# A change to a kernel

A Trainium2 kernel in raw Bass. Each change is traced through the code before it is run; then its result is given, and at the end why.

## The inputs

From the reference program:

~~~python
D_MODEL = 1024
BATCH = 1
SEQ = 256
DEPTH = 2
GRID_W = 64
CTX_LEN = 256
N_MIXERS = 2
N_A = (DEPTH + 1) // 2
N_B = DEPTH // 2
D_MIX = D_MODEL
CHUNK = 128
CM_GROUPS = 8
CM_GROUP_DIM = D_MIX // CM_GROUPS
SSM_GROUP = 16
SSM_GROUPS = D_MIX // SSM_GROUP
SSM_STATE = 64
PEER_HEADS = 8
PEER_KEYS = 128
PEER_EXPERTS = PEER_KEYS * PEER_KEYS
PEER_TOPK = 16
PEER_DKEY = 512
PEER_DHALF = PEER_DKEY // 2
PEER_BLOCK = 128
N_MOD = 6
EPS = 1e-6
CHUNK_2 = 64
QBLOCK = 128
N_A_2 = DEPTH // 2
N_B_2 = DEPTH - N_A_2
FOX_HEADS = 16
FOX_HEAD_DIM = 64
FOX_WIDTH = FOX_HEADS * FOX_HEAD_DIM
MLA_HEADS = 16
MLA_NOPE = 128
MLA_ROPE = 64
MLA_V = 128
KV_LORA = 256
Q_LORA = 768
ROPE_THETA = 10000.0
D_FF = 2816
CONV_W = 3
_drawn_inputs = setup_inputs
def setup_inputs(seed=0):
    out = dict(first_inputs(seed))
    for name, value in second_inputs(seed + 1).items():
        if name != "x":
            out[name + "_2"] = value
    return out
def setup_inputs(seed=0):
    import zlib
    import numpy as np
    out = dict(_drawn_inputs(seed))
    spreads = {}
    factors = {'ctx': 8.0,
     'c_ctx': 8.0,
     'ada_b': 2.832,
     'norm1_g': 7.885,
     'norm2_g': 8.0,
     'final_g': 2.759,
     'cm_ln_g': 8.0,
     'cm_ln_b': 8.0,
     'cm_b_s': 8.0,
     'ssm_lam_re': 8.0,
     'ssm_lam_im': 3.269,
     'ssm_log_step': 4.484,
     'ssm_b_re': 4.671,
     'ssm_b_im': 4.797,
     'ssm_c_re': 4.796,
     'ssm_c_im': 4.724,
     'peer_w_q': 3.276,
     'peer_keys': 3.295,
     'peer_u': 3.658,
     'peer_v': 3.252,
     'fox_norm_2': 8.0,
     'kv_in_norm_2': 8.0,
     'kv_norm_2': 8.0,
     'mla_norm_2': 8.0,
     'q_norm_2': 8.0,
     'ffn_norm_2': 4.926,
     'ffn_conv_b_2': 8.0,
     'final_norm_2': 2.839}
    for name, (base, spread) in spreads.items():
        noise = np.random.default_rng([zlib.crc32(name.encode()), seed]).standard_normal(out[name].shape)
        drawn = base * np.exp(spread * noise) if base else spread * noise
        out[name] = __import__('jax').numpy.asarray(drawn.astype(out[name].dtype))
    for name, factor in factors.items():
        out[name] = (out[name] * factor).astype(out[name].dtype)
    return out
~~~

## The kernel

This version passes the check below. Parts that the changes do not touch are left out, as marked.

~~~python
import math
from contextlib import ExitStack
import numpy as np
import concourse.bass as bass
from concourse import mybir
ALU = mybir.AluOpType
ACT = mybir.ActivationFunctionType
F32 = mybir.dt.float32
U32 = mybir.dt.uint32
F22 = mybir.dt.float32r
HIGH = 0xFFFFF000
AX_X = mybir.AxisListType.X
ds = bass.ds
P = 128
D = 1024
KT = D // P
SEQ = 256
TOK = 2 * SEQ
# ... lines 19 to 21 left out
GRID_W = 64
BLK = 2048
COLS = BLK // KT
SLOTS = 4
HEADS, KEYS, TOPK, DHALF = 8, 128, 16, 256
EXPERTS = KEYS * KEYS
RING = 8
GROUPS, GDIM, STATE = 64, 16, 64
# ... lines 30 to 32 left out
CG = 8
FOX_H, FOX_D = 16, 64
# ... lines 35 to 46 left out
C_ID, C_TRI, C_FOX, C_MLA, C_COS, C_SIN, C_IOTA = 0, 128, 512, 896, 1280, 1536, 1792
# ... lines 48 to 50 left out
    def __init__(self, sem, credit=0):
        self.sem, self.total, self.credit = sem, credit, credit
    def plan(self, n):
        base = self.total
        self.total += n
        return base
class Chain:
    def __init__(self, sem):
        self.sem, self.n, self.it, self.per = sem, 0, None, 0
    def link(self, eng, ins):
        self.n += 1
        ins.then_inc(self.sem, 1)
        eng.wait_ge(self.sem, self.n if self.it is None else self.it * self.per + self.n)
# ... lines 64 to 70 left out
    def __init__(self, sync=None, pe=None, act=None, dve=None, pool=None):
        self.sync, self.pe, self.act, self.dve, self.pool = sync, pe, act, dve, pool
def program(nc, t):
    with ExitStack() as ctx:
# ... lines 75 to 86 left out
        HT = sb("HT", [P, KT, TOK])
        W = sb("W", [P, SLOTS, BLK])
        CON = sb("CON", [P, C_ALL])
        SM = sb("SM", [P, 512])
        with nc.sbuf_tensor("AR", [P, 30208], F32) as whole_arena:
# ... lines 92 to 97 left out
        PS = ctx.enter_context(nc.psum_tensor("PS", [P, 8, 512], F32))
# ... lines 99 to 103 left out
        lag_scr = dram("lag_scr", [GDIM, GROUPS // CG, 2 * T8, CG * GDIM])
# ... lines 105 to 115 left out
        IDENT = CON[:, C_ID:C_ID + P]
# ... lines 117 to 121 left out
        w_full = [sem(f"w_full{s}") for s in range(SLOTS)]
        w_used = [sem(f"w_used{s}") for s in range(SLOTS)]
        uses = [0] * SLOTS
        sums_taken = Signal(sem("sums_taken"), 64)
        x_ready = Signal(sem("x_ready"))
# ... lines 127 to 130 left out
        n_turned = Signal(sem("n_turned"))
        n_ht = Signal(sem("n_ht"))
# ... lines 133 to 136 left out
        v, a, g, pe, sp = nc.vector, nc.scalar, nc.gpsimd, nc.tensor, nc.sync
# ... lines 138 to 142 left out
        def load(slot, n, src, cols=BLK):
            sp.wait_ge(w_used[slot], n + 1)
            sp.dma_start(W[:, slot, 0:cols], src).then_inc(w_full[slot], 16)
# ... lines 146 to 154 left out
        def norm(src, tbs, gain=None, mod=None, dst=None, width=D, junk=None, out_ht=True, ht_off=0, grow=None, keep=False,
                 singly=False, to_ht=True):
# ... lines 157 to 325 left out
        def add_gated(gate_of, ntb, tmp, cols=COLS):
# ... lines 327 to 341 left out
        CTX_TB, X_TB = (2, 3), (0, 1)
        FILL = 24320
        SHIFT, SCALE, NGAIN = (view(FILL + i * D, D) for i in range(3))
# ... lines 345 to 348 left out
        G2C, G2X = view(22272, D), view(23296, D)
# ... lines 350 to 354 left out
        def drain(gen):
            for _ in gen:
                pass
        def use(slot):
            uses[slot] += 1
            return uses[slot] - 1
        ada_saved = Signal(sem("ada_saved"), 2)
# ... lines 362 to 366 left out
        class Rows:
            def __init__(self, n):
# ... lines 369 to 376 left out
            def load(self, j):
                load(self.slot_of[j], self.n[j], t["ada_w"][self.layer * 24 + self.grp * 8 + j])
# ... lines 379 to 396 left out
            def add_bias(self):
                v.wait_ge(bias_in.sem, 96 if self.n_th >= 4 else 64)
                if self.n_th >= 4:
                    v.wait_ge(mod_stored.sem, 64 * (self.n_th - 3))
                v.wait_ge(w_used[self.slot_of[7]], self.n[7] + 2)
                v.tensor_tensor(self.stage.rearrange("p (a e) -> p a e", a=2), PS[0:ADA_LANES, self.bank, :].rearrange("p (a e) -> p a e", a=2),
                                self.bias, ALU.add).then_inc(self.saved.sem, 1)
            def store(self):
                a.wait_ge(self.saved.sem, self.kept + 1)
                if self.stored:
                    a.wait_ge(mod_stored.sem, self.stored)
                to = mod_scr[self.layer, :, self.grp * 2 * D:(self.grp + 1) * 2 * D].rearrange("w (j c e) -> w j c e", j=8, c=4)
# ... lines 409 to 422 stand in the diff
                rows_ = mod_scr[self.layer, self.who, first:first + 2 * D]
                eng.dma_start(AR[:, FILL:FILL + 2 * D], row(rows_)).then_inc(self.rows_in.sem, 16)
                eng.dma_start(NGAIN, row(t["norm2_g" if self.which else "norm1_g"][self.layer])).then_inc(self.rows_in.sem, 16)
            def stats(self, which=(0, 1)):
                yield from until("act", self.row0)
                for i in which:
                    tb = self.tbs[i]
                    a.wait_ge(*self.ready[i])
                    a.activation(H[:, tb, :], XA[:, tb, :], ACT.Square, accum_out=SUMSQ[:, i:i + 1]).then_inc(n_sumsq.sem, 1)
                    yield from until("act", self.row0 + i + 1)
            def roots(self, which=(0, 1)):
                yield from until("act", self.row0 + 7)
                for i in which:
                    a.wait_ge(n_var.sem, self.va + i + 1)
                    a.activation(STD[:, i:i + 1], VAR[:, i:i + 1], ACT.Sqrt).then_inc(n_std.sem, 1)
            def turned(self, which=(0, 1)):
                for b in range(2 * which[0], 2 * which[-1] + 2):
                    yield from until("act", self.row0 + 19 + 2 * b)
                    i, q = divmod(b, 2)
# ... lines 442 to 458 stand in the diff
                    v.wait_ge(n_std.sem, self.sd + i + 1)
                    dve.link(v, v.reciprocal(RSTD[:, i:i + 1], STD[:, i:i + 1]))
                    dve.link(v, v.scalar_tensor_tensor(H[:, tb, :], XA[:, tb, :], RSTD[:, i:i + 1], SCALE, ALU.mult, ALU.mult))
                    yield from until("dve", self.row0 + 11 + 2 * i)
                    v.tensor_tensor(H[:, tb, :], H[:, tb, :], SHIFT, ALU.add).then_inc(n_h.sem, 1)
            def pe(self, which=(0, 1)):
                for b in range(2 * which[0], 2 * which[-1] + 2):
# ... lines 466 to 472 stand in the diff
                    mm.then_inc(n_turned.sem, 1)
        sum_done, var_done, v_done, mix_done, mixed, added = (Signal(sem("cm_" + n)) for n in ("sum", "var", "v", "spatial", "mixed", "added"))
        class Mixer:
            MEAN, NMEAN, VARV, STDV, RV = (SM[:, 24 + 4 * i:28 + 4 * i] for i in range(5))
            IN, OUT = 1.8, 2.0
            def __init__(self, tbs, banks, ht_at, row0=0, ln=None):
# ... lines 479 to 635 left out
            def dve_out(self, b):
# ... lines 637 to 640 left out
                cols = slice(b * COLS, (b + 1) * COLS)
# ... lines 642 to 649 left out
        NCH = GROUPS // CG
        A8R = SM[:, 64:192].rearrange("p (r g) -> p r g", r=2)
        A8S = SM[:, 192:320].rearrange("p (r g) -> p r g", r=2)
        class Matrices:
            def __init__(self):
# ... lines 655 to 684 left out
            N_K = T8 * 16
            def load(self, eng):
                for dst, name in ((self.LR[:, 0], "ssm_lr"), (self.LI[:, 0], "ssm_li"), (self.LOGS[:, 0], "ssm_ls"), (self.BR, "ssm_br"),
                                  (self.BI, "ssm_bi"), (self.CR, "ssm_cr"), (self.CI, "ssm_ci")):
                    eng.dma_start(dst, t[name]).then_inc(self.par_in, 16)
# ... lines 690 to 698 left out
            def act_turned(self, c, half):
                a.wait_ge(self.mt_sums, 2 * c + half + 1)
# ... lines 701 to 711 stand in the diff
                a.wait_ge(self.mout_done, c + 1)
# ... lines 713 to 733 stand in the diff
                    for r in range(2):
                        mm = pe.matmul(PS[:, 4, i * 2 * GDIM:(i + 1) * 2 * GDIM], MIN[:, r, i, :], CST[:, r, i, :],
                                       start=(r == 0), stop=(r == 1))
                mm.then_inc(self.k_sums, 1)
            @staticmethod
            def link(ins):
                dve.link(v, ins)
# ... lines 741 to 812 left out
            def dve(self):
# ... lines 814 to 821 left out
                for c in range(NCH):
                    MIN, CST, MOUT = self.MIN[c % 2], self.CST[c % 2], self.MOUT[c % 2]
# ... lines 824 to 827 left out
                    for d in range(2):
                        half, cols = slice(d * STATE, (d + 1) * STATE), slice(d * GDIM, (d + 1) * GDIM)
# ... lines 830 to 850 left out
        u_used, v_used = Signal(sem("u_used")), Signal(sem("v_used"), RING)
        key_in = [sem(f"key_in{s}") for s in range(2)]
        q_saved, q_sums = Signal(sem("q_saved"), 2), Signal(sem("q_sums"))
        s_sums, s_saved = Signal(sem("s_sums")), Signal(sem("s_saved"))
        ids_ready, top_shift, exp_done = Signal(sem("ids_ready")), Signal(sem("top_shift")), Signal(sem("exp_done"))
# ... lines 856 to 861 left out
        qw_full, qw_used = ([sem(f"query_{n}{p}") for p in range(3)] for n in ("full", "used"))
        class Peer:
            UV = view(0, RING, 2 * D)
            KEY = view(16384, 2, 4, KEYS)
            QT = view(17408, 4, 2 * P)
            S = view(18432, 2, 2, KEYS)
# ... lines 868 to 870 left out
            HP = P // 2
# ... lines 872 to 882 left out
            ACTV = SM[:, 308:340].rearrange("p (t k) -> p t k", t=2)
            GELU = SM[:, 372:404].rearrange("p (t k) -> p t k", t=2)
# ... lines 885 to 892 stand in the diff
                self.rb = ring_use[0]
# ... lines 894 to 902 stand in the diff
                self.gd, self.wr, self.dr = gelu_done.plan(self.rows), w_ready.plan(self.rows), diag_ready.plan(self.rows)
# ... lines 904 to 907 left out
            def first_tb(self, s):
                return self.streams[s // HEADS][0][0]
            def load_key(self, s):
                if s > 1:
                    sp.wait_ge(s_sums.sem, self.sm + s - 1)
                elif self.sm:
                    sp.wait_ge(s_sums.sem, self.sm)
                sp.dma_start(self.KEY[:, s % 2], t["peer_keys"][self.layer, :, s % HEADS].rearrange("p a b k -> p (a b) k")
# ... lines 916 to 922 stand in the diff
                    sp.wait_ge(qw_used[p], 2 * n - 1 + half)
# ... lines 924 to 936 stand in the diff
                        self.load_query(s, half)
                for s in range(2):
                    self.load_key(s)
                sp.wait_ge(n_h.sem, norm2d.h_at)
# ... lines 941 to 952 left out
                for s in range(self.heads - 3, self.heads):
                    for half in range(2):
                        sp.wait_ge(*self.query_used(s, half))
            def sync(self, fill):
                for s in range(3):
# ... lines 958 to 963 stand in the diff
                        next(fill, None)
                        if s + 3 < self.heads:
                            if i == 1:
                                self.load_key(s + 3)
                            if i in (self.Q_ROWS // 2 + 2, self.Q_ROWS + 1):
# ... lines 969 to 974 stand in the diff
                    if j % 2 == 0:
                        pe.wait_ge(*self.query_full(s, j // 2))
                    pe.wait_ge(q_saved.sem, self.qs + 4 * s + j - 1)
                    weights = self.query_weights(s, j // 2)
# ... lines 979 to 984 left out
            def scores(self, s):
                pe.wait_ge(key_in[s % 2], (self.kb + s // 2 + 1) * 16)
                pe.wait_ge(q_saved.sem, self.qs + 4 * s + 4)
                if self.sv + s:
                    pe.wait_ge(s_saved.sem, self.sv + s)
                for j in range(2):
                    for half in range(2):
                        for c in range(2):
                            mm = pe.matmul(PS[:, 2, (2 * j + half) * KEYS:(2 * j + half + 1) * KEYS],
# ... lines 994 to 1006 stand in the diff
                    s, i = divmod(r, 2 * TOPK)
                    now["pe"] = r
                    if i == 0 and s + 2 < self.heads:
                        if (s + 2) % HEADS == 0:
                            pe.wait_ge(sums_taken.sem, self.ht_at[(s + 2) // HEADS])
# ... lines 1012 to 1030 left out
                drain(fill)
            def save_query(self, s, j):
                if j % 2:
# ... lines 1034 to 1059 stand in the diff
                    for k in range(TOPK):
                        r = u * TOPK + k
# ... lines 1062 to 1104 left out
                yield
            def choose(self, u):
# ... lines 1107 to 1113 stand in the diff
                dve.link(v, v.tensor_tensor(self.CAND.rearrange("p (a b) -> p a b", a=TOPK),
                                            TV[:, 0, :].unsqueeze(2).to_broadcast([P, TOPK, TOPK]),
# ... lines 1116 to 1139 left out
            def add_rows(self, u):
# ... lines 1141 to 1146 left out
                for i in range(2):
                    for c in range(2):
                        out, here, cols = slice(i * self.HP, (i + 1) * self.HP), slice(c * self.HP, (c + 1) * self.HP), slice(c * 512, (c + 1) * 512)
                        one = v.tensor_tensor(self.YG[out, cols], PS[here, 4 + (u % 2) * 2 + i, :], gate[here, cols], ALU.mult)
                dve.link(v, one)
                v.tensor_tensor(XA[:, tb, :], XA[:, tb, :], self.YG, ALU.add).then_inc(y_taken.sem, 1)
# ... lines 1153 to 1161 stand in the diff
                self.gates(0)
                for u in range(self.units):
                    if u % (2 * HEADS) == 0:
                        v.wait_ge(n_h.sem, self.streams[u // (2 * HEADS)][2])
# ... lines 1166 to 1195 left out
        class Ends:
            GAINS = [view(FILL + i * D, D) for i in range(2)]
            JUNK = view(FILL + 2 * D, D)
            def __init__(self, row0):
                self.row0 = row0
                self.xr = x_ready.total - 2
                self.ss, self.va, self.sd, self.hh = n_sumsq.plan(4), n_var.plan(4), n_std.plan(4), n_h.plan(4)
                self.tu, self.ht = n_turned.plan(4), n_ht.plan(4)
            def load(self):
                for one, gain in zip(self.GAINS, (t["final_g"], t["fox_norm"])):
                    sp.dma_start(one, row(gain)).then_inc(ends_in, 16)
# ... lines 1207 to 1364 left out
            def act_turned(self, c):
                a.wait_ge(ut_sums.sem, self.us + c + 1)
                if c and self.who:
                    a.wait_ge(v_sums.sem, self.vs + c)
                a.copy(self.ut(c), PS[:, self.turn_banks[c % len(self.turn_banks)], 0:CG * XB].rearrange("p (g k) -> p g k", g=CG)
                       ).then_inc(ut_saved.sem, 1)
# ... lines 1371 to 1397 left out
            def dve(self):
                for c in range(NCH):
                    yield from until("dve", self.chunk_row + c * self.CHUNK + 8)
                    self.dve_backward(c)
# ... lines 1402 to 1408 left out
            def __init__(self, states, row0):
                self.states, self.row0 = states, row0
                self.si = step_in.plan(16)
            def load(self):
                sp.dma_start(AR[:, FILL + 4352:FILL + 4608], step_scr).then_inc(step_in.sem, 16)
# ... lines 1414 to 1432 left out
            def __init__(self, row0):
                self.row0 = row0
# ... lines 1435 to 1471 left out
        G1X, TMP, SG = view(27392, D), view(28416, 2, COLS), view(28928, 2, COLS)
        in_sums, scan, placed = sem("ssm_in_sums"), sem("ssm_scan"), sem("ssm_placed")
        slo_in, dt_in = ([sem(f"ssm_{n}{u}") for u in range(3)] for n in ("slo_in", "lags_in"))
        y_sums, y_saved, yt_sums, sg_done = (sem("ssm_" + n) for n in ("y_sums", "y_saved", "y_turned", "sigmoid"))
# ... lines 1476 to 1491 left out
            def act_keep(self, c):
                a.wait_ge(state_sums, c + 1)
                if c >= 2:
                    a.wait_ge(v_sums.sem, self.vs + c - 1)
                a.copy(STATES_T[c % 2], PS[:, self.SUM_BANKS[c % 2], :].rearrange("p (i x) -> p i x", i=2)).then_inc(state_kept, 1)
# ... lines 1497 to 1541 left out
        class Outputs:
            NW, N_D, STEPS = 8, T8 * 16, 4
            def __init__(self, states):
                self.states = states
                self.n_out = [use(s) for _ in range(2) for s in range(4)]
                self.st = sums_taken.plan(NCH + 2 * self.NW)
                self.si = step_in.plan(16)
                self.gi = gate_in.plan(16)
# ... lines 1550 to 1613 left out
            def pe_turn(self, c):
                pe.wait_ge(y_saved, c + 1)
                if c >= 2:
                    pe.wait_ge(sums_taken.sem, self.st + c - 1)
                for s in range(T8):
                    mm = pe.transpose(PS[:, 4 + c % 2, s * XB:(s + 1) * XB], YC[c % 2][:, s, :], IDENT[0:XB, 0:XB])
                mm.then_inc(yt_sums, 1)
# ... lines 1621 to 1626 left out
            def sums(self, n, tb):
                return PS[:, self.bank(n, tb), tb * COLS:(tb + 1) * COLS]
            def pe_project(self):
                pe.wait_ge(sums_taken.sem, self.st + NCH)
                last = [(n, tb) for tb in range(2) for n in range(self.NW - 2, self.NW)]
                for n, tb in [(n, tb) for n in range(self.NW - 2) for tb in range(2)] + last:
# ... lines 1633 to 1639 left out
                    if tb:
                        mm.then_inc(w_used[s], 1)
                    elif n == self.NW - 1:
                        mm.then_inc(in_sums, 1)
            def act_project(self):
                for n in range(1, self.NW - 2, 2):
# ... lines 1646 to 1659 stand in the diff
                dve.link(v, v.tensor_tensor(x, self.sums(n - 1, tb), SG[:, tb, :], ALU.mult))
                dve.link(v, v.tensor_tensor(x, x, G1X[:, cols], ALU.mult))
# ... lines 1662 to 1674 left out
        prep = Matrices()
        bs_in = sem("cm_bias_in")
        cond_in, cond_done, con_in, ctx_in, x_in = (sem(n) for n in ("cond_in", "cond_done", "consts_in", "ctx_in", "x_in"))
        ada = [Rows(n) for n in range(6)]
        norm1c = Norm(0, 0, CTX_TB, (0, 1), (ctx_in, 16))
# ... lines 1680 to 1686 stand in the diff
        mixx = Mixer(X_TB, (3,), norm1x.ht_at, row0=26)
# ... lines 1688 to 1694 stand in the diff
        statec = States(CTX_TB, (3,), (3,), (3,), [CTX_SLM], [CTX_UC], [CTX_UCG], lambda c: CTX_UT,
                        lambda c: [(16 * i, 16 * i + 16, CTX_V[i][:, :, :, c * CG:(c + 1) * CG]) for i in range(2)],
# ... lines 1697 to 1700 left out
        normd = Norm(1, 0, X_TB, (4, 5), [(x_ready.sem, x1_ready + 1), (x_ready.sem, x1_ready + 2)])
        statex = XStates(X_TB, (0, 1, 2, 3), (2, 3), (0, 1), X_SLM, X_UC, X_UCG, lambda c: UTL[:, c * CG:(c + 1) * CG, :],
# ... lines 1703 to 1711 stand in the diff
            sp.wait_ge(mod_stored.sem, 384)
            sp.dma_start(XA[:, 0:2, :], t["x"].rearrange("(t p) d -> p t d", p=P)).then_inc(x_in, 16)
            sp.wait_ge(prep.k_out, NCH * prep.N_K)
            sp.dma_start(H[:, 0:2, :], t["pos"].rearrange("(t p) d -> p t d", p=P)).then_inc(x_in, 16)
            sp.wait_ge(n_h.sem, norm2c.h_at)
# ... lines 1717 to 1805 left out
        def first_sync():
# ... lines 1807 to 1842 left out
            for b in range(1, 4):
                mixc.load_out(b)
                for at in (2 * b + 4, 2 * b + 5):
                    ada[4 + at // 8].load(at % 8)
# ... lines 1847 to 1852 stand in the diff
            sp.wait_ge(x_ready.sem, x1_ready + 2)
            sp.dma_start(SM[:, 64:64 + 4 * GROUPS], step_scr).then_inc(step_in.sem, 16)
# ... lines 1855 to 1880 left out
        def first_pe():
# ... lines 1882 to 1893 left out
            drain(mixc.pe_turn())
            drain(ada[4].pe(blocks=range(2, 4)))
            prep.pe(5)
            drain(ada[4].pe(blocks=range(4, 6)))
            for b in range(4):
# ... lines 1899 to 1911 stand in the diff
            peer0.pe(fill_pe(), rest_of_matrices)
# ... lines 1913 to 1925 left out
            for c in range(1, NCH):
                outs.pe_out(c)
# ... lines 1928 to 1935 stand in the diff
            a.activation(CS, SM[:, 24:24 + 2 * KT].rearrange("p (k c) -> p k c", c=2), ACT.Silu).then_inc(cond_done, 1)
            prep.act_functions()
            drain(norm1c.stats())
            drain(norm1c.roots())
# ... lines 1940 to 1942 left out
            def matrices(c):
                for half in range(2):
                    prep.act_turned(c, half)
                prep.act_store(c)
# ... lines 1947 to 1966 left out
            matrices(5)
            for b in range(4):
# ... lines 1969 to 1981 stand in the diff
            a.wait_ge(prep.mout_out, 7 * 16)
            peer0.act(fill_act(), rest_of_matrices, first_block_norm())
            drain(normd.turned((0,)))
            drain(normd.stats((1,)))
# ... lines 1986 to 2002 left out
            for c in range(1, NCH):
                if c == 2:
                    outs.act_place(1, 0)
                if c == 3:
                    for q in range(1, 4):
                        outs.act_place(1, q)
                outs.act_save(c)
# ... lines 2010 to 2021 stand in the diff
                v.memset(PS[:, bank, :], 0.0).then_inc(ada_saved.sem, 1)
            prep.dve_arguments()
            drain(norm1c.variances())
# ... lines 2025 to 2027 left out
            matrices = prep.dve()
# ... lines 2029 to 2043 left out
            drain(mixc.dve_mix())
# ... lines 2045 to 2063 stand in the diff
                statex.dve_backward(c)
            def backward_of(j):
                if j % 7 == 0:
                    statex.dve_backward(NCH // 2 + j // 7 - 1)
# ... lines 2068 to 2077 stand in the diff
            g.dma_start(BS, t["cm_bs"]).then_inc(bs_in, 16)
            g.dma_start(CTX_LN, row(t["cm_ln"])).then_inc(bs_in, 16)
# ... lines 2080 to 2084 left out
            g.wait_ge(sums_taken.sem, mixc.tk + 16)
            norm2c.load(g)
# ... lines 2087 to 2093 stand in the diff
        PIECES = ((0, P), (P, 3 * P))
        SCORES = 3 * P
        att_sums, neg_ready, pv_sums = (sem("att_" + n) for n in ("sums", "negmax", "pv_sums"))
        s_taken, att_exp, pt_sums, pt_saved, o_taken = (primed("att_" + n) for n in ("s_taken", "exp", "turned", "pt_saved", "o_taken"))
        def fox(ht_at):
# ... lines 2099 to 2121 left out
            st = sums_taken.total - 8
# ... lines 2123 to 2309 left out
            def __init__(self, layer, tmp, turned_at):
                self.layer, self.tmp, self.turned_at = layer, tmp, turned_at
# ... lines 2312 to 2323 left out
            def act(self):
                for b in range(self.PIECES):
                    a.wait_ge(rows_masked, self.PIECES * self.layer + b + 1)
                    a.copy(self.place(0, b), self.tmp[:, b, :].rearrange("p (k t) -> p k t", k=4)).then_inc(n_ht.sem, 1)
# ... lines 2328 to 2361 left out
                def act():
                    for s in range(2):
                        save_high(s, 0)
                @staticmethod
                def dve():
                    v.wait_ge(first_in, 32 * (layer + 1))
                    for s in range(2):
                        split_block(s, 0)
# ... lines 2370 to 2787 left out
    rows = np.repeat(np.arange(SEQ // GRID_W, dtype=np.float32), GRID_W)
    cols = np.tile(np.arange(GRID_W, dtype=np.float32), SEQ // GRID_W)
# ... lines 2790 to 2835 left out
    half = ROPE // 2
# ... lines 2837 to 2865 left out
~~~

## The check

Each version is built for the chip and then run in the instruction-level simulator with its race detector on. The run must end, and the outputs must be finite and agree with the reference within bounds. A version can fail by a data race, a semaphore race, a deadlock, NaN or inf, wrong values, a read of memory that it has not written, or a refusal by the build. The simulator fills memory that was never written with NaN and refuses most reads of bytes that still belong to an earlier tile.

## Change 1, to the kernel above

~~~diff
--- before.py
+++ after.py
@@ -409,14 +409,15 @@
                 for c in range(4):
                     a.dma_start(to[:, :, c], self.stage[32 * c:32 * c + 2, :].rearrange("w (j e) -> w j e", j=8)).then_inc(mod_stored.sem, 16)
         class Norm:
-            def __init__(self, layer, which, tbs, banks, ready, row0=0):
+            def __init__(self, layer, which, tbs, banks, ready, row0=0, taken=sums_taken):
+                self.taken = taken
                 self.ready = ready if isinstance(ready, list) else [ready, ready]
                 self.layer, self.which, self.tbs, self.banks, self.row0 = layer, which, tbs, banks, row0
                 self.who = 1 if tbs == CTX_TB else 0
                 self.rows_in = c_rows_in if (layer, tbs) == (0, CTX_TB) else load_in
                 self.li = self.rows_in.plan(32)
                 self.ss, self.va, self.sd, self.hh = n_sumsq.plan(2), n_var.plan(2), n_std.plan(2), n_h.plan(2)
-                self.tu, self.tk = n_turned.plan(4), sums_taken.plan(4)
+                self.tu, self.tk = n_turned.plan(4), taken.plan(4)
                 self.ht_at, self.h_at = self.tk + 4, self.hh + 2
             def load(self, eng):
                 first = self.which * 3 * D
@@ -442,17 +443,19 @@
                     at = self.tbs[i] * P
                     a.wait_ge(n_turned.sem, self.tu + b + 1)
                     a.copy(HT[:, 4 * q:4 * q + 4, at:at + P],
-                           PS[:, self.banks[b % len(self.banks)], :].rearrange("p (k t) -> p k t", k=4)).then_inc(sums_taken.sem, 1)
+                           PS[:, self.banks[b % len(self.banks)], :].rearrange("p (k t) -> p k t", k=4)).then_inc(self.taken.sem, 1)
             def variances(self, which=(0, 1)):
                 for i in which:
                     yield from until("dve", self.row0 + 3)
                     v.wait_ge(n_sumsq.sem, self.ss + i + 1)
                     v.tensor_scalar(VAR[:, i:i + 1], SUMSQ[:, i:i + 1], 1.0 / D, EPS, ALU.mult, ALU.add).then_inc(n_var.sem, 1)
-            def apply(self, which=(0, 1)):
-                if 0 in which:
+            def scales(self):
+                v.wait_ge(self.rows_in.sem, self.li + 32)
+                dve.link(v, v.scalar_tensor_tensor(SCALE, SCALE, 1.0, NGAIN, ALU.add, ALU.mult))
+            def apply(self, which=(0, 1), scaled=False):
+                if 0 in which and not scaled:
                     yield from until("dve", self.row0 + 9)
-                    v.wait_ge(self.rows_in.sem, self.li + 32)
-                    dve.link(v, v.scalar_tensor_tensor(SCALE, SCALE, 1.0, NGAIN, ALU.add, ALU.mult))
+                    self.scales()
                 for i in which:
                     tb = self.tbs[i]
                     yield from until("dve", self.row0 + 10 + 2 * i)
@@ -466,7 +469,8 @@
                     yield from until("pe", self.row0 + 18 + 2 * b)
                     i, q = divmod(b, 2)
                     pe.wait_ge(n_h.sem, self.hh + i + 1)
-                    pe.wait_ge(sums_taken.sem, self.tk + b + 1 - len(self.banks))
+                    if b >= len(self.banks) or self.taken is sums_taken:
+                        pe.wait_ge(self.taken.sem, self.tk + b + 1 - len(self.banks))
                     for k in range(4):
                         mm = pe.transpose(PS[:, self.banks[b % len(self.banks)], k * P:(k + 1) * P],
                                           H[:, self.tbs[i], (4 * q + k) * P:(4 * q + k + 1) * P], IDENT)
@@ -701,11 +705,12 @@
                 if c:
                     a.wait_ge(self.mt_out, c * 32)
                 a.copy(self.MT[half].rearrange("p (b g) x -> p b (g x)", b=2), PS[:, 2:4, :]).then_inc(self.mt_saved, 1)
-            def act_store(self, c):
+            def act_keep(self, c):
                 a.wait_ge(self.k_sums, c + 1)
                 if c:
                     a.wait_ge(self.k_out, c * self.N_K)
                 a.copy(self.KS.rearrange("p d g x -> p g d x"), PS[:, 4, 0:2 * P].rearrange("p (g d x) -> p g d x", g=CG, d=2)).then_inc(self.k_saved, 1)
+            def act_states(self, c):
                 a.wait_ge(self.mt_saved, 2 * c + 2)
                 for half in range(2):
                     a.dma_start(min_scr[c, :, half * D:(half + 1) * D], self.MT[half].rearrange("p g x -> p (g x)")).then_inc(self.mt_out, 16)
@@ -713,21 +718,32 @@
                 if c:
                     a.wait_ge(self.mout_out, c * 16)
                 a.dma_start(mout_scr[c], self.MOUT[c % 2].rearrange("p r g x -> p (r g x)")).then_inc(self.mout_out, 16)
-                a.wait_ge(self.k_saved, c + 1)
+            def store_lags(self, eng, c):
+                eng.wait_ge(self.k_saved, c + 1)
                 for s in range(T8):
                     step = T8 - 1 if s else 2 * T8 - 1
-                    a.dma_start(lag_scr[:, c, s:s + step + 1:step], self.KS[s * GDIM:(s + 1) * GDIM].rearrange("p d g x -> p d (g x)")
+                    eng.dma_start(lag_scr[:, c, s:s + step + 1:step], self.KS[s * GDIM:(s + 1) * GDIM].rearrange("p d g x -> p d (g x)")
                                 ).then_inc(self.k_out, 16)
+            def act_store(self, c):
+                self.act_keep(c)
+                self.act_states(c)
+                self.store_lags(a, c)
             def pe(self, c):
+                for half in range(2):
+                    self.pe_turn(c, half)
+                self.pe_lags(c)
+            def pe_turn(self, c, half):
+                MIN = self.MIN[c % 2]
+                pe.wait_ge(self.min_done, c + 1)
+                if c + half:
+                    pe.wait_ge(self.mt_saved, 2 * c + half)
+                for b in range(CG):
+                    i, r = (half * CG + b) // 2, b % 2
+                    mm = pe.transpose(PS[:, 2 + b // 4, (b % 4) * P:(b % 4 + 1) * P], MIN[:, r, i, :], IDENT)
+                mm.then_inc(self.mt_sums, 1)
+            def pe_lags(self, c):
                 MIN, CST = self.MIN[c % 2], self.CST[c % 2]
                 pe.wait_ge(self.min_done, c + 1)
-                for half in range(2):
-                    if c + half:
-                        pe.wait_ge(self.mt_saved, 2 * c + half)
-                    for b in range(CG):
-                        i, r = (half * CG + b) // 2, b % 2
-                        mm = pe.transpose(PS[:, 2 + b // 4, (b % 4) * P:(b % 4 + 1) * P], MIN[:, r, i, :], IDENT)
-                    mm.then_inc(self.mt_sums, 1)
                 if c:
                     pe.wait_ge(self.k_saved, c)
                 for i in range(CG):
@@ -885,8 +901,8 @@
             GATE = SM[:, 436:468].rearrange("p (t k) -> p t k", t=2)
             WGT = SM[:, 340:372].rearrange("p (t k) -> p t k", t=2)
             Q_ROWS, SCORE_ROW, LEAD, DIAG_LEAD = 26, 29, 2, 1
-            def __init__(self, layer, streams, ht_at):
-                self.layer, self.streams, self.ht_at = layer, streams, ht_at
+            def __init__(self, layer, streams, ht_at, taken=sums_taken, n_first=None):
+                self.layer, self.streams, self.ht_at, self.taken = layer, streams, ht_at, taken
                 self.heads = HEADS * len(streams)
                 self.units = 2 * self.heads
                 self.rows = self.units * TOPK
@@ -894,9 +910,10 @@
                 ring_use[0] += self.rows // RING
                 self.kb = key_use[0]
                 key_use[0] += self.heads // 2
-                self.n_q = [(use(0), use(1)) for _ in range(self.heads)] if layer == 0 else None
+                self.n_q = [n_first] + [(use(0), use(1)) for _ in range(self.heads - 1)] if layer == 0 else None
                 self.w_at = list(uses)
                 self.uu, self.vu = u_used.plan(self.rows), v_used.plan(self.rows)
+                self.hs, self.hq = q_saved.plan(5), q_sums.plan(5)
                 self.qs, self.qm = q_saved.plan(4 * self.heads), q_sums.plan(2 * self.heads)
                 self.sm, self.sv = s_sums.plan(self.heads), s_saved.plan(self.heads)
                 self.ir, self.tsh, self.ed = ids_ready.plan(self.units), top_shift.plan(self.units), exp_done.plan(self.units)
@@ -916,7 +933,7 @@
                              ).then_inc(key_in[s % 2], 16)
             def load_query(self, s, half):
                 if self.layer == 0:
-                    load(half, self.n_q[s][half], t[f"peer_w_q{self.layer}"][(s % HEADS) * 2 + half])
+                    load(self.query_slot(s, half), self.n_q[s][half], t[f"peer_w_q{self.layer}"][(s % HEADS) * 2 + half])
                     return
                 p, n = s % 3, s // 3
                 if n:
@@ -924,13 +941,17 @@
                 elif p < 2:
                     sp.wait_ge(w_used[2 * p + half], self.w_at[2 * p + half] + 1)
                 sp.dma_start(self.query_weights(s, half), t[f"peer_w_q{self.layer}"][2 * s + half]).then_inc(qw_full[p], 16)
+            def query_slot(self, s, half):
+                return half if s else 2 + half
             def query_weights(self, s, half):
-                p = s % 3 if self.layer else 0
+                if self.layer == 0:
+                    return W[:, self.query_slot(s, half), :]
+                p = s % 3
                 return W[:, 2 * p + half, :] if p < 2 else (H if half else XA)[:, 2:4, :].rearrange("p t d -> p (t d)")
             def query_full(self, s, half):
-                return (qw_full[s % 3], (s // 3 + 1) * 32) if self.layer else (w_full[half], (self.n_q[s][half] + 1) * 16)
+                return (qw_full[s % 3], (s // 3 + 1) * 32) if self.layer else (w_full[self.query_slot(s, half)], (self.n_q[s][half] + 1) * 16)
             def query_used(self, s, half):
-                return (qw_used[s % 3], s // 3 * 2 + half + 1) if self.layer else (w_used[half], self.n_q[s][half] + 2)
+                return (qw_used[s % 3], s // 3 * 2 + half + 1) if self.layer else (w_used[self.query_slot(s, half)], self.n_q[s][half] + 2)
             def sync_ahead(self):
                 for s in (2, 0, 1):
                     for half in range(2):
@@ -958,6 +979,8 @@
                     self.load_key(s)
                     for half in range(2):
                         self.load_query(s, half)
+                    if s < 2:
+                        prep.store_lags(sp, NCH - 2 + s)
                 for s in range(self.heads):
                     for i in range(2 * TOPK):
                         now["sp"] = s * 2 * TOPK + i
@@ -969,6 +992,35 @@
                                 self.load_query(s + 3, int(i > self.Q_ROWS))
                 now["sp"] = DONE
                 drain(fill)
+            def first_queries(self, tb):
+                pe.wait_ge(self.taken.sem, self.ht_at[0] - 2 + 2 * tb)
+                first = self.first_tb(0) * P + tb * P
+                for j in range(4):
+                    if j % 2 == 0:
+                        pe.wait_ge(*self.query_full(0, j // 2))
+                    pe.wait_ge(q_saved.sem, (self.qs if tb else self.hs) + j - 1)
+                    weights = self.query_weights(0, j // 2)
+                    for k in range(KT):
+                        mm = pe.matmul(PS[:, j % 2, tb * P:(tb + 1) * P], weights[:, k * COLS + (j % 2) * P:k * COLS + (j % 2 + 1) * P],
+                                       HT[:, k, first:first + P], start=(k == 0), stop=(k == KT - 1))
+                    if tb:
+                        mm.then_inc(self.query_used(0, j // 2)[0] if j % 2 else q_sums.sem, 1)
+                    else:
+                        mm.then_inc(q_sums.sem, 1)
+            def first_scores(self, tb):
+                pe.wait_ge(key_in[0], (self.kb + 1) * 16)
+                if tb:
+                    pe.wait_ge(q_saved.sem, self.qs + 4)
+                else:
+                    pe.wait_ge(q_saved.sem, self.hs + 4)
+                    if self.sv:
+                        pe.wait_ge(s_saved.sem, self.sv)
+                for half in range(2):
+                    for c in range(2):
+                        mm = pe.matmul(PS[:, 2, (2 * tb + half) * KEYS:(2 * tb + half + 1) * KEYS],
+                                       self.QT[:, half * 2 + c, tb * P:(tb + 1) * P], self.KEY[:, 0, half * 2 + c, :],
+                                       start=(c == 0), stop=(c == 1))
+                mm.then_inc(s_sums.sem if tb else q_sums.sem, 1)
             def queries(self, s):
                 first = self.first_tb(s) * P
                 for j in range(4):
@@ -994,13 +1046,14 @@
                                            self.QT[:, half * 2 + c, j * P:(j + 1) * P], self.KEY[:, s % 2, half * 2 + c, :],
                                            start=(c == 0), stop=(c == 1))
                 mm.then_inc(s_sums.sem, 1)
-            def pe(self, fill, after_first=None):
-                pe.wait_ge(sums_taken.sem, self.ht_at[0])
-                for s in range(2):
-                    drain(self.queries(s))
-                    self.scores(s)
-                    if after_first and s == 0:
+            def pe(self, fill, after_first):
+                for tb in range(2):
+                    self.first_queries(tb)
+                    self.first_scores(tb)
+                    if tb == 0:
                         after_first()
+                drain(self.queries(1))
+                self.scores(1)
                 left = iter(())
                 for r in range(self.rows):
                     u, k = divmod(r, TOPK)
@@ -1034,26 +1087,40 @@
                     a.wait_ge(*self.query_used(s, j // 2))
                 else:
                     a.wait_ge(q_sums.sem, self.qm + 2 * s + j // 2 + 1)
-                a.copy(self.QT[:, j, :], PS[:, j % 2, 0:2 * P]).then_inc(q_saved.sem, 1)
+                cols = slice(0 if s else P, 2 * P)
+                a.copy(self.QT[:, j, cols], PS[:, j % 2, cols]).then_inc(q_saved.sem, 1)
+            def save_first_query(self, j):
+                a.wait_ge(q_sums.sem, self.hq + j + 1)
+                a.copy(self.QT[:, j, 0:P], PS[:, j % 2, 0:P]).then_inc(q_saved.sem, 1)
+            def save_first_scores(self):
+                a.wait_ge(q_sums.sem, self.hq + 5)
+                if self.ir:
+                    a.wait_ge(ids_ready.sem, self.ir)
+                a.copy(self.S[:, 0].rearrange("p h k -> p (h k)"), PS[:, 2, 0:2 * KEYS]).then_inc(q_saved.sem, 1)
             def save_scores(self, s):
                 a.wait_ge(s_sums.sem, self.sm + s + 1)
                 if self.ir + 2 * s:
                     a.wait_ge(ids_ready.sem, self.ir + 2 * s)
-                a.copy(self.S.rearrange("p t h k -> p (t h k)"), PS[:, 2, :]).then_inc(s_saved.sem, 1)
+                if s == 0:
+                    a.copy(self.S[:, 1].rearrange("p h k -> p (h k)"), PS[:, 2, 2 * KEYS:4 * KEYS]).then_inc(s_saved.sem, 1)
+                else:
+                    a.copy(self.S.rearrange("p t h k -> p (t h k)"), PS[:, 2, :]).then_inc(s_saved.sem, 1)
             def exps(self, u):
                 j = u % 2
                 a.wait_ge(top_shift.sem, self.tsh + u + 1)
                 a.activation(self.EX[:, j, :], self.TS[:, j, :], ACT.Exp, bias=self.NTOP[:, j:j + 1],
                              accum_out=self.SUM[:, j:j + 1]).then_inc(exp_done.sem, 1)
-            def act(self, fill, after_first=None, tail=iter(())):
+            def act(self, fill, after_first, tail=iter(())):
+                for j in range(4):
+                    self.save_first_query(j)
+                self.save_first_scores()
+                after_first()
                 for s in range(2):
                     for j in range(4):
                         self.save_query(s, j)
                         if s and j % 2:
                             self.exps(j // 2)
                     self.save_scores(s)
-                    if after_first and s == 0:
-                        after_first()
                 saves = {-(-self.Q_ROWS * (j + 1) * KT // (4 * KT)) + 2: j for j in range(4)}
                 for u in range(self.units):
                     a.wait_ge(gate_ready.sem, self.gr + u + 1)
@@ -1107,7 +1174,10 @@
                 s, j = divmod(u, 2)
                 TV, TI, S, S2, TS, TC, TABU, TAB, OH, K12 = (self.TV, self.TI, self.S, self.S2, self.TS, self.TC, self.TABU, self.TAB,
                                                              self.OH, self.K12)
-                v.wait_ge(s_saved.sem, self.sv + s + 1)
+                if u:
+                    v.wait_ge(s_saved.sem, self.sv + s + 1)
+                else:
+                    v.wait_ge(q_saved.sem, self.hs + 5)
                 yield from self.best16([TV[:, 0, :], TV[:, 1, :]], [TI[:, 0, :], TI[:, 1, :]], [S[:, j, 0, :], S[:, j, 1, :]],
                             [S2[:, 0, :], S2[:, 1, :]])
                 v.tensor_copy(self.IXF, TI)
@@ -1153,9 +1223,11 @@
                 if u % (2 * HEADS) >= 2 * HEADS - 2:
                     v.wait_ge(y_taken.sem, self.yt + u + 1)
                     v.memset(SM[:, 500:501], 0.0).then_inc(x_ready.sem, 1)
-            def dve(self, fill, tail=iter(())):
+            def dve(self, fill, tail=iter(()), after_first=None):
                 for u in range(2):
                     drain(self.choose(u))
+                    if after_first and u == 0:
+                        after_first()
                 for i in range(2):
                     half = slice(i * self.HP, (i + 1) * self.HP)
                     dve.link(v, v.tensor_copy(self.EYES[half], IDENT[half, half]))
@@ -1646,14 +1718,14 @@
                     a.wait_ge(w_used[n % 4], self.n_out[n] + 2)
                     a.wait_ge(sums_taken.sem, self.st + NCH + 4 * (n // 2))
                     a.activation(SG, PS[:, n % 4, :].rearrange("p (t c) -> p t c", t=2), ACT.Sigmoid).then_inc(sg_done, 1)
+            def act_last(self, tb):
                 n = self.NW - 1
-                a.wait_ge(sums_taken.sem, self.st + NCH + 4 * (n // 2))
-                for tb in range(2):
-                    if tb:
-                        a.wait_ge(w_used[n % 4], self.n_out[n] + 2)
-                    else:
-                        a.wait_ge(in_sums, 3)
-                    a.activation(SG[:, tb, :], self.sums(n, tb), ACT.Sigmoid).then_inc(sg_done, 1)
+                if tb:
+                    a.wait_ge(w_used[n % 4], self.n_out[n] + 2)
+                else:
+                    a.wait_ge(sums_taken.sem, self.st + NCH + 4 * (n // 2))
+                    a.wait_ge(in_sums, 3)
+                a.activation(SG[:, tb, :], self.sums(n, tb), ACT.Sigmoid).then_inc(sg_done, 1)
             def dve_gated(self, n, tb):
                 cols = slice(n // 2 * COLS, (n // 2 + 1) * COLS)
                 dst, x = XA[:, tb, cols], TMP[:, tb, :]
@@ -1680,7 +1752,8 @@
         CTX_LN = AR[:, 16384:16384 + 2 * D]
         mixc = Mixer(CTX_TB, (0, 1), norm1c.ht_at, ln=CTX_LN)
         mixc_ready = x_ready.plan(1) + 1
-        norm2c = Norm(0, 1, CTX_TB, (0, 1), (x_ready.sem, mixc_ready))
+        first_query = (use(2), use(3))
+        norm2c = Norm(0, 1, CTX_TB, (0, 1, 4, 5), (x_ready.sem, mixc_ready))
         g2c_at = (c_g2_in.sem, c_g2_in.plan(16) + 16)
         pos_ready = x_ready.plan(1) + 1
         norm1x = Norm(0, 0, X_TB, (3,), (x_ready.sem, pos_ready), row0=0)
@@ -1688,7 +1761,8 @@
         mixx_ready = x_ready.plan(1) + 1
         norm2x = Norm(0, 1, X_TB, (3,), (x_ready.sem, mixx_ready), row0=mixx.end + 1)
         g2x_at = (g2_in.sem, g2_in.plan(16) + 16)
-        peer0 = Peer(0, [(CTX_TB, G2C, norm2c.h_at, g2c_at), (X_TB, G2X, norm2x.h_at, g2x_at)], [norm2c.ht_at, norm2x.ht_at])
+        peer0 = Peer(0, [(CTX_TB, G2C, norm2c.h_at, g2c_at), (X_TB, G2X, norm2x.h_at, g2x_at)], [norm2c.ht_at, norm2x.ht_at],
+                     n_first=first_query)
         HALF_ROWS = 2 * HEADS * TOPK
         ctx_ready = x_ready.plan(2) + 2
         normc = Norm(1, 0, CTX_TB, (3,), (x_ready.sem, ctx_ready), row0=HALF_ROWS + 6)
@@ -1703,9 +1777,10 @@
                          lambda c: [(0, XB, VX[c * 2 // NCH][:, 1:XB + 1, :, c * CG % HALF:c * CG % HALF + CG])], normd.ht_at)
         outs = Outputs(statex)
         x2_ready = x_ready.plan(2)
-        norm2d = Norm(1, 1, X_TB, (6, 7, 0, 1), [(x_ready.sem, x2_ready + 1), (x_ready.sem, x2_ready + 2)])
+        norm2d = Norm(1, 1, X_TB, (6, 7, 0, 1), [(x_ready.sem, x2_ready + 1), (x_ready.sem, x2_ready + 2)],
+                      taken=n_ht)
         g2d_at = (g2_in.sem, g2_in.plan(16) + 16)
-        peer1 = Peer(1, [(X_TB, G2X, norm2d.h_at, g2d_at)], [norm2d.ht_at])
+        peer1 = Peer(1, [(X_TB, G2X, norm2d.h_at, g2d_at)], [norm2d.ht_at], taken=n_ht)
         x_ready.plan(2)
         ends = Ends(2 * HEADS * TOPK - TOPK + 5)
         def fill_sync():
@@ -1847,6 +1922,7 @@
             for b in range(4, 8):
                 ada[5].load(b)
             peer0.sync(fill_sync())
+            sp.wait_ge(u_used.sem, peer0.uu + peer0.rows - 2)
             for b in range(4):
                 statex.load_in(b)
             sp.wait_ge(lag_out, 16)
@@ -1899,13 +1975,16 @@
                 drain(mixc.pe_out(b))
                 at = (2 * b + 6) % 8
                 drain(ada[4 if b == 0 else 5].pe(blocks=range(at, at + 2)))
-            prep.pe(6)
-            drain(ada[5].pe(blocks=range(6, 8)))
+            prep.pe_turn(6, 0)
+            prep.pe_lags(6)
+            prep.pe_turn(6, 1)
+            pe.wait_ge(prep.k_saved, 7)
             drain(norm2c.pe())
-            pe.wait_ge(ada_saved.sem, ada[5].kept + 1)
             def rest_of_matrices():
-                pe.wait_ge(s_saved.sem, 1)
+                pe.wait_ge(q_saved.sem, peer0.hs + 5)
                 prep.pe(7)
+                drain(ada[5].pe(blocks=range(6, 8)))
+                pe.wait_ge(ada_saved.sem, ada[5].kept + 1)
                 pe.wait_ge(prep.mt_saved, 2 * NCH)
                 pe.wait_ge(prep.k_saved, NCH)
             pe.wait_ge(prep.mt_saved, 2 * 7)
@@ -1928,8 +2007,8 @@
                 outs.pe_turn(c - 1)
             outs.pe_turn(NCH - 1)
             outs.pe_project()
-            drain(norm2d.pe())
-            peer1.pe(ends.pe(0))
+            drain(norm2d.pe((0,)))
+            peer1.pe(ends.pe(0), lambda: drain(norm2d.pe((1,))))
             drain(ends.pe(1))
         def first_act():
             a.wait_ge(cond_in, 16)
@@ -1969,13 +2048,20 @@
                 drain(mixc.act_out(b))
                 if b == 2:
                     ada[4].store()
-            drain(norm2c.stats())
-            drain(norm2c.roots())
-            matrices(6)
+            a.activation(SM[:, 503:504], IDENT[:, 0:1], ACT.Sqrt)
+            for i in range(2):
+                drain(norm2c.stats((i,)))
+                drain(norm2c.roots((i,)))
+                prep.act_turned(6, i)
+            prep.act_keep(6)
+            prep.act_states(6)
             drain(norm2c.turned())
-            ada[5].store()
             def rest_of_matrices():
-                matrices(7)
+                for half in range(2):
+                    prep.act_turned(7, half)
+                prep.act_states(7)
+                prep.act_keep(7)
+                ada[5].store()
             def first_block_norm():
                 yield from normd.stats((0,))
                 yield from normd.roots((0,))
@@ -2010,12 +2096,15 @@
                 outs.act_gelu(c - 1)
             outs.act_gelu(NCH - 1)
             outs.act_project()
+            outs.act_last(0)
+            a.activation(SM[:, 503:504], IDENT[:, 0:1], ACT.Sqrt)
             drain(norm2d.stats((0,)))
             drain(norm2d.roots((0,)))
+            outs.act_last(1)
+            drain(norm2d.turned((0,)))
             drain(norm2d.stats((1,)))
             drain(norm2d.roots((1,)))
-            drain(norm2d.turned())
-            peer1.act(ends.act(0))
+            peer1.act(ends.act(0), lambda: drain(norm2d.turned((1,))))
             drain(ends.act(1))
         def first_dve():
             for bank in (6, 7):
@@ -2045,19 +2134,21 @@
             some(10)
             for b in range(4):
                 some(3)
+                if b == 3:
+                    norm2c.scales()
                 drain(mixc.dve_out(b))
                 if b == 1:
                     ada[4].add_bias()
             mixc.dve_mark()
-            drain(norm2c.variances())
-            drain(norm2c.apply())
-            ada[5].add_bias()
+            for i in range(2):
+                drain(norm2c.variances((i,)))
+                drain(norm2c.apply((i,), True))
             drain(matrices)
             v.wait_ge(prep.a8_out, 16)
             def first_block_norm():
                 yield from normd.variances((0,))
                 yield from normd.apply((0,))
-            peer0.dve(fill_dve(), first_block_norm())
+            peer0.dve(fill_dve(), first_block_norm(), ada[5].add_bias)
             drain(normd.variances((1,)))
             drain(normd.apply((1,)))
             for c in range(NCH // 2):
@@ -2068,10 +2159,11 @@
             outs.dve_scan(0, backward_of)
             outs.dve_scan(1)
             outs.dve_project()
+            norm2d.scales()
             for tb in range(2):
                 outs.dve_last(tb)
                 drain(norm2d.variances((tb,)))
-                drain(norm2d.apply((tb,)))
+                drain(norm2d.apply((tb,), True))
             peer1.dve(ends.dve(0))
             drain(ends.dve(1))
         def first_pool():
@@ -2087,7 +2179,6 @@
             g.dma_start(G2C, row(mod_scr[0, 1, 5 * D:6 * D])).then_inc(c_g2_in.sem, 16)
             g.wait_ge(prep.mout_out, NCH * 16)
             g.wait_ge(prep.mt_out, NCH * 32)
-            g.wait_ge(prep.k_out, NCH * prep.N_K)
             peer0.pool()
             peer1.pool()
         first_block = Stage(sync=first_sync, pe=first_pe, act=first_act, dve=first_dve, pool=first_pool)
~~~

### Trace

1. Hunks in diff order.
- `Norm` gains `taken`. `tk`, the increments of `turned` and the wait of `pe` use it, and that wait is dropped for `b < len(banks)` when `taken` is not `sums_taken`. `scales` is split from `apply`.
- `Matrices`: `act_store` becomes `act_keep`, `act_states` and `store_lags(eng, c)`; `pe` becomes `pe_turn` and `pe_lags`. PSUM banks 2, 3, 4; semaphores k_saved, k_out, mt_saved.
- `Peer`: in layer 0, head 0 weights go to W slots 2 and 3. There are 5 extra q_saved and q_sums counts, and head 0 runs per token block (banks 0, 1, 2; QT, S, HT). `sync` stores lags 6 and 7.
- `Outputs.act_project` is split into `act_last(tb)`.
- norm2c gets banks (0,1,4,5); norm2d and peer1 use n_ht.
- The stage functions are reordered, two dummy Sqrt writes to SM column 503 are added, an SP wait on u_used is added, and the Pool wait on k_out is removed.

2. Counts of q_sums and q_saved. `first_queries(0)` gives q_sums hq+1..hq+4 and `first_scores(0)` gives hq+5. ACT waits `self.hq + j + 1`, then `self.hq + 5`. In the tb=1 pass, j=0 and j=2 give qm+1 and qm+2, while j=1 and j=3 increment w_used[2] and w_used[3]; `save_query(0, j)` waits for exactly these. On q_saved, ACT gives four saves and one score save, so qs = hs+5, matching `plan(5)`. With credit 2 and hs=2 in peer0, j=0 waits for 1 and passes. The counts agree.

3. Banks 0 and 1 in the first queries. With tb=0, j=2 reuses bank 0 after `hs + 1`, so save 0 is done; j=3 waits hs+2. With tb=1, j=0 waits qs-1 = hs+4, so all four saves are done, and j=1 waits qs. A start matmul clears the whole bank's bits, but the earlier group in that bank is finished and saved by then. `save_query` for s=0 copies columns 128:256 and the first saves copied 0:128, so QT is filled once each way. Closed by `(self.qs if tb else self.hs) + j - 1`.

4. Bank 2, peer0. `first_scores(0)` writes columns 0:256 after `pe.wait_ge(prep.mt_saved, 2 * 7)`. Does `prep.pe(7)` destroy these scores? `rest_of_matrices` begins with `pe.wait_ge(q_saved.sem, peer0.hs + 5)`, so ACT has copied them. Before tb=1 writes 256:512, PE waits mt_saved 16. `save_scores(0)` copies 256:512 only. Unit 0 reads S[:,0] after hs+5, unit 1 reads S[:,1] after sv+1, and the later save into S still waits ids_ready for two units. Closed.

5. Bank 4 and norm2c. `pe_lags(6)` writes bank 4 and PE waits k_saved 7 before `norm2c.pe()`, whose b=2 uses bank 4. `pe_lags(7)` rewrites bank 4 when `first_queries(0)` has waited only for tk+2. ACT drains all four `turned` copies before `save_first_query(0)`, and PE has waited hs+5, so b=2 is copied. The weaker wait tk-3 for b=0 is covered: n_h follows x_ready, which follows all four `dve_out` calls.

6. Lag stores. `store_lags(sp, 6)` waits k_saved 7, given by `act_keep(6)`, whose k_out demand 6*N_K comes from ACT's own earlier stores. `act_keep(7)` waits k_out 7*N_K, met by SP's store 6, issued before `load_query(1)`. Store 7 waits k_saved 8. Can SP be stuck in `load_query(1)` on a slot still holding an ada[5] block? PE runs those blocks after `prep.pe(7)`, which needs k_saved 7 and mt_saved, not k_saved 8. No cycle. k_out from two queues is separated, since every `act_keep(c)` waits for all earlier stores.

7. First-query slots. `first_query = (use(2), use(3))` stands after mixc and before mixx, and the load stands in SP's prologue before the fill, so the use numbers keep issue order. If ada[5] blocks 6 or 7 occupied slots 2 or 3, there would be a cycle: the load would wait on blocks that now run after `first_queries(0)`. `slot_of` is left out; the printed lines do not show such an overlap.

8. `ada[5].add_bias` now follows `choose(0)`. DVE waits w_used, which PE supplies before waiting ada_saved. ACT's `ada[5].store` waits for DVE, and `choose(0)` needs hs+5, already given. `exps(0)` comes later on ACT; whether `choose` waits exp_done is in left-out lines, but unit 1 is chosen before `gates`, and the earlier order also kept exps in head 1. No cycle is shown.

9. Norm2c interleaving. ACT does `act_turned(6,0)` before `stats((1,))`, so min_done 7 must precede DVE's `variances((1,))`. The amount done by `some(10)` and four `some(3)` is left out, so a cycle can be neither shown nor excluded. `norm2c.scales()` before `dve_out(3)` needs Pool to pass sums_taken `mixc.tk + 16`; the mixer's counts are left out too.

10. Pool without the k_out wait. Gathers write UV, arena 0:16384. Pool still waits mt_out and mout_out. KS's address is left out; the kept `sp.wait_ge(prep.k_out, NCH * prep.N_K)` directly before the H load fits KS lying in H. This stays an open risk.

11. Peer1. `norm2d.pe((0,))` uses banks 6 and 7. `first_queries(0)` uses banks 0 and 1 after n_ht tk+2. `norm2d.pe((1,))` then writes banks 0 and 1 without a taken wait, but `first_scores(0)` has waited hs+4 on the same in-order PE, so ACT's reads are done. `first_queries(1)` waits tk+4, so the transposes have been copied. The last output sums for tb=1 may be unread by DVE while `first_scores(0)` writes bank 2. `bank(n, tb)` is left out. The norm2d banks (6,7,0,1) avoid 2 to 5, which fits the final sums there, perhaps 4 and 5 for tb=1; no collision is shown.

12. Output tail. `act_last(1)` needs PE's w_used and precedes `turned((0,))`. DVE does `dve_last(0)`, apply 0, `dve_last(1)`, with each ACT partner earlier or independent. The Sqrt dummy reads IDENT, already loaded for earlier transposes. `u_used` reaches uu+rows without any later SP step, so the new SP wait ends.

13. The riskiest shown access is the reuse of banks 0, 1 and 2 between the half-head queries, the matrices and norm2d. It is closed by the hs+4 and hs+5 waits. Residual risks, by likelihood: a cycle from hidden slots or DVE progress, then a race on KS or bank 2. No printed line makes a failure, so the forecast is a pass.

Verdict before the run: it passes the check (chance of passing: 65 in 100).

### Result

The version failed with a data race.

~~~text
RaceCondition: Single-core race (core 0)
WRITE(AR) without proper synchronization with prior op READ(AR) which is PE instruction #2005, but this WRITE is only synchronized with PE instructions through #2004. The current op is SDMA packets on SWDGE queue 0 (qPoolDynamic) engines 0,1,2,3,4,5,6,7,8,9,10,11,12,13,14,15 (#12 on engine 0).
Prior Instruction I-3078 :  PE Matmult wait:S[ssm_lags_saved]>=7 out=[dt.float32@PS_set+2048:[[4096, 128], [1, 32]]] in=[dt.float32@AR_set+8704:[[30208, 128], [1, 32]], dt.float32@AR_set+13440:[[30208, 128], [1, 128]]] start_tensor_calc=True stop_tensor_calc=False tile_size=(128, 128) tile_position=(0, 0) 
Current Instruction I-25938 :  PL DMACopy out=[dt.float32@AR_set+8192:[[30208, 128], [1, 2048]]] in=[dt.float32@in_peer_uv_set:[[2048, 32768], [1, 2048]], dt.uint32@AR_set+21764:[[30208, 128], [1, 1]], R[Pool_last_index_25936]] queue=qPoolDynamic mode=Copy oob_is_err=True cce_op=AluOpType.bypass single_packet=False ant_dge_precooked=False  update:S[uv_full4]+=16
~~~

## Trying a fix

The message names a Pool gather into AR columns 8192 to 10239, UV slot 4, with `uv_full4` as its completion semaphore. The earlier read is PE's matmul into PS+2048, bank 4, of AR+8704 and AR+13440, waiting for 7 lag saves: the first product of `pe_lags(7)`. Pool is ordered only through PE #2004, one instruction before it. `mt_out` at 256 reaches PE only through chunk 7's turns, because `mt_saved` follows `mt_sums`, and `mout_out` proves nothing about chunk 7's lag products. Deleting `g.wait_ge(prep.k_out, NCH * prep.N_K)` cut the chain `k_sums`, `k_saved`, `k_out`. Step 10 weighed that wait for KS alone. Pool has to wait past all lag products before the gather into UV slot 4. Restoring the line supplies this, and also covers KS, whose address is left out; a wait on `k_saved` would not cover KS.

~~~diff
--- before.py
+++ after.py
@@ -2180,4 +2180,5 @@
             g.wait_ge(prep.mout_out, NCH * 16)
             g.wait_ge(prep.mt_out, NCH * 32)
+            g.wait_ge(prep.k_out, NCH * prep.N_K)
             peer0.pool()
             peer1.pool()
~~~

The full `k_out` count follows SP's last lag store, hence `k_saved` 8, `k_sums` 8 and every product of `pe_lags(7)`, so the gather is ordered after both AR reads. SP issues that store after `load_query(1)`, whose printed releases come from PE and need no gather, so no cycle through Pool is seen. No count changes. The remaining risk is a fault hidden behind this one, chiefly bank 2 or the output tail before `peer1`, where `bank(n, tb)` is left out. Chance of passing: 70 in 100.

The patched version passed the check.

The run confirms that the restored wait orders the gathers after the lag products; the patched version was not run on a chip. It cures the fault with more order than the reported reads need, for which `k_sums` at `NCH` is enough. The full `k_out` count gives up the change's removal of this wait, so gathers again follow the last lag stores. Covering KS rests on a left-out address, so that need is unproven.

## Why change 1 failed

A wait protects what every stage behind it has finished. Before the change, the `k_out` count on Pool implied `k_saved`, which `act_store` (the code now in `act_keep`) raised only after `a.wait_ge(self.k_sums, c + 1)`, and `k_sums` rides on the last lag matmul. The `mt_out` and `mout_out` counts implied it too, because ACT issued those stores after that same wait. The change cut both paths: it deleted the `k_out` wait on Pool, and for chunk 7 it put `act_states` before `act_keep`. A chip could be harmed too: nothing else printed orders the DMA after the read, and lag matrices built from overwritten `CST` would be wrong.

The trace in hindsight. Step 10 went wrong: "Gathers write UV, arena 0:16384. Pool still waits mt_out and mout_out." Both quoted sentences are true; the fault lies in what the step drew from them. It took the deleted wait to guard only KS, the source of the lag stores, and left that as "an open risk". It did not ask which PE reads in the arena `k_out` covered. `prep.pe(7)` still issues the turns before the lag products, as before the change, and ACT's new order of `act_states(7)` before `act_keep(7)` shows that the remaining waits can be met with the lag matmuls still to run. The addresses of `MIN` and `CST` are not printed before the message, but the loss of that order is.

Step 6 checked the lag stores for cycles and `k_out` counts, not for who had relied on `k_out`. Step 13 repeats the error of step 10: among its residual risks it names a race on KS, not one on `MIN` or `CST`. The in-order argument of step 11 for banks 0 and 1 holds.

To carry over. When a wait on a late stage is removed, or the work in front of a remaining signal is reordered, trace the old wait back through every earlier stage it implied, and check that each reader of the memory about to be overwritten is still proved finished by a remaining wait; a sibling branch of the same producer (here the transposes) does not cover the matmuls issued after it.
